# A change to a kernel

A Trainium2 kernel in raw Bass. Each change is traced through the code before it is run; then its result is given, and at the end why.

## The inputs

From the reference program:

~~~python
D_MODEL = 1024
BATCH = 1
SEQ = 512
DEPTH = 1
CHUNK = 64
Q_BLOCK = 128
FOX_HEADS = 8
FOX_HEAD_DIM = 64
FOX_WIDTH = FOX_HEADS * FOX_HEAD_DIM
DIFF_HEADS = 4
DIFF_HALF_DIM = 64
DIFF_HEAD_DIM = 2 * DIFF_HALF_DIM
DIFF_WIDTH = DIFF_HEADS * DIFF_HEAD_DIM
MIX_WIDTH = FOX_WIDTH + DIFF_WIDTH
IN_COLS = 3 * FOX_WIDTH + FOX_HEADS + 3 * DIFF_WIDTH
PEER_HEADS = 8
PEER_N_KEYS = 128
PEER_N_EXPERTS = PEER_N_KEYS * PEER_N_KEYS
PEER_HALF_DIM = 128
PEER_QUERY_DIM = 2 * PEER_HALF_DIM
PEER_TOPK = 16
PEER_TOKEN_BLOCK = 128
RMS_EPS = 1e-6
kernel_name = "hybrid_fox_diffattn_peer_block"
_drawn_inputs = setup_inputs
def setup_inputs(seed: int = 0) -> dict:
    key = jax.random.key(seed)
    ks = jax.random.split(key, 17)
    f32 = jnp.float32
    n = lambda k, shape, sc: jax.random.normal(k, shape, f32) * sc
    return {
        "x": n(ks[0], (BATCH, SEQ, D_MODEL), 1.0),
        "norm1_g": 1.0 + n(ks[1], (DEPTH, D_MODEL), 0.02),
        "w_in": n(ks[2], (DEPTH, D_MODEL, IN_COLS), D_MODEL ** -0.5),
        "b_f": 2.5 + n(ks[3], (DEPTH, FOX_HEADS), 0.5),
        "lambda_q1": n(ks[4], (DEPTH, DIFF_HALF_DIM), 0.1),
        "lambda_k1": n(ks[5], (DEPTH, DIFF_HALF_DIM), 0.1),
        "lambda_q2": n(ks[6], (DEPTH, DIFF_HALF_DIM), 0.1),
        "lambda_k2": n(ks[7], (DEPTH, DIFF_HALF_DIM), 0.1),
        "subln_g": 1.0 + n(ks[8], (DEPTH, DIFF_HEAD_DIM), 0.02),
        "w_out": n(ks[9], (DEPTH, MIX_WIDTH, D_MODEL), MIX_WIDTH ** -0.5),
        "norm2_g": 1.0 + n(ks[10], (DEPTH, D_MODEL), 0.02),
        "peer_w_q": n(ks[11], (DEPTH, D_MODEL, PEER_HEADS * PEER_QUERY_DIM), D_MODEL ** -0.5),
        "peer_sub_keys": n(ks[12], (DEPTH, PEER_HEADS, 2, PEER_N_KEYS, PEER_HALF_DIM), PEER_HALF_DIM ** -0.5),
        "peer_u": n(ks[13], (DEPTH, PEER_N_EXPERTS, D_MODEL), D_MODEL ** -0.5),
        "peer_v": n(ks[14], (DEPTH, PEER_N_EXPERTS, D_MODEL), 0.5),
        "final_g": 1.0 + n(ks[15], (D_MODEL,), 0.02),
    }
def setup_inputs(seed=0):
    import zlib
    import numpy as np
    out = dict(_drawn_inputs(seed))
    spreads = {}
    factors = {}
    for name, (base, spread) in spreads.items():
        noise = np.random.default_rng([zlib.crc32(name.encode()), seed]).standard_normal(out[name].shape)
        drawn = base * np.exp(spread * noise) if base else spread * noise
        out[name] = __import__('jax').numpy.asarray(drawn.astype(out[name].dtype))
    for name, factor in factors.items():
        out[name] = (out[name] * factor).astype(out[name].dtype)
    return out
~~~

## The kernel

This version passes the check below. Parts that the changes do not touch are left out, as marked.

~~~python
import math
from contextlib import ExitStack
import concourse.bass as bass
from concourse import mybir
F32 = mybir.dt.float32
I32 = mybir.dt.int32
U32 = mybir.dt.uint32
ALU = mybir.AluOpType
ACT = mybir.ActivationFunctionType
AX = mybir.AxisListType.X
P = 128
HALF_BANK = 256
BANK = 512
EPS = 1e-6
BIG = 1e30
HUGE = 3e38
LAMBDA_INIT = 0.8 - 0.6 * math.exp(-0.3 * 0)
GROUPS = [[0], [1, 2, 3]]
SEQ_TILES = 4
HOST_HEADS = 7
SHARE_ATTEND = [1.5, 2.2, 3.3, 4.4]
SHARE_ROWS = (3.6, 3.6)
SHARE_COLS = (1.0, 2.2)
EARLY_HEADS = 3
TURN_LAG, VALUES_LAG = 3, 4
JOINS = 3
COLS = 4
U_RING = 4
V_RING = 4
W_RING = 2
EARLY_PLACES = 6
EARLY_SLABS = 18
FORE_PLACES = 4
WARM_UPS = 12
S_RING = 6
LATE_HEADS = 4
LATE_EVERY = 5
BEHIND = 2
FOX = 512
def weight_slabs(w_in, w_out, peer_w_q, heads):
    def rows(a):
        return a.reshape(-1, P, a.shape[1]).transpose(1, 0, 2).reshape(P, -1)
    starts = [base + c for base in (0, FOX, 2 * FOX, 3 * FOX + heads, 4 * FOX + heads, 5 * FOX + heads)
              for c in range(0, FOX, HALF_BANK)]
    d = w_out.shape[0]
    return ([rows(w_in[:, c:c + HALF_BANK]) for c in starts]
            + [rows(w_out[r:r + BANK, c:c + BANK]) for r in range(0, d, BANK) for c in range(0, d, BANK)]
            + [rows(peer_w_q[:, c:c + HALF_BANK]) for c in range(0, peer_w_q.shape[1], HALF_BANK)]
            + [rows(w_in[:, 3 * FOX:3 * FOX + heads])])
def build(nc, x, x_cols, gain_cols, first_halves, slabs, f_cols, b_f, lambda_q1, lambda_k1, lambda_q2, lambda_k2, subln_g,
          norm2_g, sub_cols, peer_u, peer_v, peer_uv, final_g, out):
    _, SEQ, D = x.shape
    KC = D // P
    FH = b_f.shape[1]
    HD = lambda_q1.shape[1]
    DH = subln_g.shape[1]
    NDH = D // 2 // DH
    FW = FH * HD
    TILES = SEQ // P
    K1 = P
    PH = sub_cols.shape[1] // (2 * P)
    TOPK = 16
    SLAB = HALF_BANK
    CHUNK = 64
    slopes = [2.0 ** (-8.0 * (i + 1) / NDH) for i in range(NDH)]
    HEADS = TILES * PH
# ... lines 67 to 72 left out
    N_IN, N_OUT = len(in_kinds), (D // BANK) ** 2
    VALUE_SLABS = [s for s in range(len(in_kinds)) if in_kinds[s][0] == "vb"]
    ITEMS = FH + NDH
    MAPS = FH + 2 * NDH
    def maps_of(item):
        return [item] if item < FH else [FH + 2 * (item - FH), FH + 2 * (item - FH) + 1]
    def item_of(m):
        return m if m < FH else FH + (m - FH) // 2
    def items_of(half):
        return range(FH) if half == 0 else range(FH, ITEMS)
    def run_of(g, half):
        return [(t, it) for t in GROUPS[g] for it in items_of(half)]
    def steps_of(g, half):
        return len(run_of(g, half)) + VALUES_LAG
    def at_step(g, half, step):
        run = run_of(g, half)
        return run[step] if 0 <= step < len(run) else None
# ... lines 90 to 95 left out
    def joined_no(t, item):
        return NDH * t + item - FH
    def parts_of(g, s):
        return list(range(len(GROUPS[g]))) if in_rows(g, s) else [0, 1]
    def turned(g, s):
        return len(GROUPS[g]) == 1 and in_kinds[s][0] not in ("va", "vb")
    def in_rows(g, s):
        return in_kinds[s][0] in ("va", "vb") or turned(g, s)
    def projections(g, lo, hi):
        ps = []
        for s in range(lo, hi):
            ps += [("project", g, s, q) for q in parts_of(g, s)]
            if s > 0 and turned(g, s - 1) and s > lo:
                ps += [("turn", g, s - 1)]
        assert not turned(g, hi - 1)
        return ps
# ... lines 112 to 126 left out
    def woven(a, b):
        def placed(ps):
            total, at, out = sum(share(p) for p in ps), 0.0, []
            for p in ps:
                at += share(p)
                out.append((at / total, p))
            return out
        return [p for _, p in sorted(placed(a) + placed(b), key=lambda x: x[0])]
# ... lines 135 to 145 left out
        def over(t, half):
            return len(items_of(half)) * (tiles.index(t) + 1) - 1 + VALUES_LAG
# ... lines 148 to 189 left out
    GRP = TOPK // COLS
    SLOTS = HOST_HEADS * GRP
    GAPS = 2 * COLS + 1
# ... lines 193 to 195 left out
    AFTER = [[] for _ in range(SLOTS * GAPS)]
# ... lines 197 to 203 left out
    HOSTED_PIECES = BEFORE + [p for ps in AFTER for p in ps]
    g_late = len(GROUPS) - 1
    LATE_PE, LATE_ACT = {}, {}
# ... lines 207 to 212 left out
    ORDER = HOSTED_PIECES + [LATE_PE[k] for k in sorted(LATE_PE)]
    MM = []
# ... lines 215 to 242 left out
    MM_HOSTED = mm_no[("keys", PH - LATE_HEADS - 1, GROUPS[-1][-1])] + 1
# ... lines 244 to 248 left out
    def mm_done(name):
        return mm_no[name] + 1
    ON_SCALAR = ("factors", "project", "turn", "mixT", "hT", "query", "keys")
    with ExitStack() as ctx:
        def sb(name, shape, dt=F32):
            return ctx.enter_context(nc.sbuf_tensor(name, shape, dt))
        def sem(name):
            return ctx.enter_context(nc.semaphore(name))
# ... lines 257 to 346 left out
        MAP_SLABS = [EARLY_SLABS + 2, EARLY_SLABS + 3]
# ... lines 348 to 351 left out
        def halves_of(m):
            return [m[:, k * 2 * D:(k + 1) * 2 * D] for k in range(2)]
        row_mem = [m for flat in (v_flat, map_mem) for m in halves_of(flat)]
        row_mem += [store[:, 0:PH * 2 * K1], mix_mem[:, :]]
        FREE_ROWS = len(row_mem)
        row_mem += [m for flat in (ur_flat, vr_flat) for m in halves_of(flat)]
        RING = len(row_mem)
        row_mem += [m for flat in (w_flat, act_mem) for m in halves_of(flat)]
        FULL_RING = len(row_mem)
        FULL_FROM = LATE_EVERY * LATE_HEADS * COLS + FULL_RING
        place_rows, places = {}, []
# ... lines 363 to 371 left out
        def bank(name):
            return ctx.enter_context(nc.psum_tensor(name, [P, BANK], F32))
# ... lines 374 to 415 left out
        gexp_done = sem("gexp_done")
        gneg_done = sem("gneg_done")
        u_in = [sem(f"u_in{i}") for i in range(U_RING)]
        v_in = [sem(f"v_in{i}") for i in range(V_RING)]
        row_in = [sem(f"row_in{i}") for i in range(FULL_RING)]
        dot_done = sem("dot_done")
        gelu_done = sem("gelu_done")
        coef_done = sem("coef_done")
        diag_done = sem("diag_done")
        v_used = sem("v_used")
        acc_drained = sem("acc_drained")
        fin_step = sem("fin_step")
        fin_root = sem("fin_root")
        last_made = sem("last_made")
        last_squared = sem("last_squared")
        last_scaled = sem("last_scaled")
        hn_ready = sem("hn_ready")
        out_done = sem("out_done")
        def bank_of(n):
            return (mm if n < MM_HOSTED else mm[0:2] + [sc_b[0]])[n % len(mm)]
        def emptied(name):
            scalar = name[0] in ON_SCALAR
            count = sum((u[0] in ON_SCALAR) == scalar for u in MM[:mm_no[name] + 1])
            return (mm_copied if scalar else mm_drained), count
        FORE_SLABS = slab_order.index((1, N_IN // 2 - 1)) + 1
# ... lines 441 to 448 left out
        def slab_place(n):
            earlier = [m for m in range(n) if slab_places[m] == slab_places[n]]
            return slab_places[n], earlier[-1] if earlier else -1
        def slab_count(n):
            return 1 + (slab_count(slab_place(n)[1]) if slab_place(n)[1] >= 0 else 0)
        def slab_view(n, sl):
            w = slab_mem[slab_place(n)[0]]
            if N_IN <= sl < N_IN + N_OUT:
                return w.rearrange("p (c n) -> p c n", n=BANK)
            return w.rearrange("p (c n) -> p c n", c=KC)
        HOSTED = HOST_HEADS * TOPK
        def row_place(n, c):
            i = TOPK * n + c - HOSTED
            return places[i], place_rows[places[i]].index(i) + 1
        def u_row(n, c):
            return row_mem[row_place(n, c)[0]][:, 0:D]
        def v_row(n, c):
            return row_mem[row_place(n, c)[0]][:, D:2 * D]
        def by_row(n, c):
            return GRP * n + GRP - 2 + c - (GRP - 2) * COLS + 1
        def group_at(k):
            return k // GRP, k // GRP % 2, k % GRP * COLS
        def pieces_in(n, grp, gap):
            return AFTER[(n * GRP + grp) * GAPS + gap]
        TK = 22
        TK_IDX = 21
        PARTS = 9
        UNITS = (TOPK << 8, 1 << 8)
        assert UNITS[1] >= K1
        FIN = 3
# ... lines 479 to 481 left out
        def _(sp):
            sp.dma_start(gain_c[:, :], gain_cols).then_inc(g1_in, 16)
            sp.dma_start(xs[:, :], x_cols[0]).then_inc(xt_in, 16)
            def load_slab(n):
                g, sl = slab_order[n]
                place, before = slab_place(n)
                if before >= 0:
                    sp.wait_ge(mm_full, slab_last_use[slab_order[before]] + 1)
                elif n in MAP_SLABS:
                    sp.wait_ge(pv_done, ITEMS)
                sp.dma_start(slab_mem[place], slabs[sl]).then_inc(slab_in[place], 16)
            mid = KC * SLAB // 2
            sp.dma_start(slab_mem[0][:, 0:mid], first_halves[0]).then_inc(first_slab, 16)
# ... lines 495 to 519 left out
            for t in range(TILES - 1):
# ... lines 521 to 524 left out
                sp.dma_start(out[0, t * P:(t + 1) * P, :], fin[:, :]).then_inc(out_done, 16)
            sp.wait_ge(fin_step, FIN * TILES)
            sp.dma_start(out[0, SEQ - P:SEQ, BANK:D], fin[:, BANK:D]).then_inc(out_done, 16)
            sp.wait_ge(last_scaled, 1)
            sp.dma_start(out[0, SEQ - P:SEQ, 0:BANK], fin[:, 0:BANK]).then_inc(out_done, 16)
            sp.wait_ge(out_done, 16 * (TILES + 2))
        @block.gpsimd
        def _(pool):
# ... lines 533 to 535 left out
            for side, unit in enumerate(UNITS):
                nc.gpsimd.iota(place_tags[:, side, :].bitcast(I32), pattern=[[unit, TOPK]], base=0, channel_multiplier=0).then_inc(pool_const, 1)
                nc.gpsimd.memset(place_bits[:, side, :].bitcast(I32), (TOPK - 1) * unit).then_inc(pool_const, 1)
            pool.wait_ge(pool_const, 7)
            nc.gpsimd.affine_select(out=ident[:, :], in_=ident[:, :], compare_op=ALU.not_equal, fill=1.0,
                                    base=0, pattern=[[-1, P]], channel_multiplier=1).then_inc(pool_const, 1)
            nc.gpsimd.affine_select(out=causal[:, SEQ - P:SEQ], in_=causal[:, SEQ - P:SEQ], compare_op=ALU.is_ge, fill=-BIG,
                                    base=0, pattern=[[-1, P]], channel_multiplier=1).then_inc(pool_const, 1)
            def gather_u(n, c):
                if n or c >= U_RING:
                    pool.wait_ge(dot_done, TOPK * n + c + 1 - U_RING)
                nc.gpsimd.indirect_dma_start(
                    out=u_ring[:, c % U_RING, :], out_offset=None, in_=peer_u[0],
                    in_offset=bass.IndirectOffsetOnAxis(ap=eidx[n % 3][:, c:c + 1], axis=0)).then_inc(u_in[c % U_RING], 16)
            def gather_v(n, c):
                if n or c >= V_RING:
                    pool.wait_ge(v_used, TOPK * n + c + 1 - V_RING)
                nc.gpsimd.indirect_dma_start(
                    out=v_ring[:, c % V_RING, :], out_offset=None, in_=peer_v[0],
                    in_offset=bass.IndirectOffsetOnAxis(ap=eidx[n % 3][:, c:c + 1], axis=0)).then_inc(v_in[c % V_RING], 16)
            def gather_row(n, c):
                place, lap = row_place(n, c)
                if lap > 1:
                    pool.wait_ge(v_used, HOSTED + place_rows[place][lap - 2] + 1)
                elif place == 0:
                    pool.wait_ge(pv_done, len(item_list))
                elif place == FREE_ROWS - 1:
                    pool.wait_ge(mm_full, mm_done(("mixT", TILES - 1, 1)))
                elif place == FREE_ROWS:
                    pool.wait_ge(dot_done, HOSTED)
                elif place == FREE_ROWS + 2:
                    pool.wait_ge(v_used, HOSTED)
                elif place == RING:
                    pool.wait_ge(mm_full, len(MM))
                nc.gpsimd.indirect_dma_start(
                    out=row_mem[place], out_offset=None, in_=peer_uv,
                    in_offset=bass.IndirectOffsetOnAxis(ap=eidx[n % 3][:, c:c + 1], axis=0)).then_inc(row_in[place], 16)
            def numbers_of(n):
                pool.wait_ge(topk_step, TK * n + TK_IDX)
            numbers_of(0)
            for c in range(COLS):
                if c == 2:
                    pool.wait_ge(mm_full, mm_done(("query", 0, 2)))
                gather_u(0, c)
            for n in range(HOST_HEADS):
# ... lines 581 to 603 left out
            def mm_bank(name):
                n = mm_no[name]
                if n >= len(mm):
                    pe.wait_ge(*emptied(MM[n - len(mm)]))
                return bank_of(n)
            def transposes(name, src):
                b = mm_bank(name)
                for j in range(4):
                    last = nc.tensor.transpose(b[:, j * P:(j + 1) * P], src(j), ident[:, :])
                last.then_inc(mm_full, 1)
            def slab(g, sl):
                n = slab_order.index((g, sl))
                pe.wait_ge(slab_in[slab_place(n)[0]], 16 * slab_count(n))
                return slab_view(n, sl)
            def rows_out(name, j, w):
                bk = mm_bank(name)
                for c in range(KC):
                    if name[1:3] == (0, 0) and c % 4 == 0:
                        pe.wait_ge(xt_ready, c // 4 + 1)
                        if c:
                            pe.wait_ge(slab_in[0], 16)
                        else:
                            pe.wait_ge(first_slab, 16)
                    last = nc.tensor.matmul(bk[:, 0:SLAB], (qT if name[0] == "query" else actT)[:, c, j * P:(j + 1) * P], w[:, c, :],
                                            start=(c == 0), stop=(c == KC - 1))
                last.then_inc(mm_full, 1)
            def cols_out(name, n, w, q):
                bk = mm_bank(name)
                for c in range(KC):
                    last = nc.tensor.matmul(bk[:, 0:n], w[:, c, q * P:(q + 1) * P], actT[:, c, 0:n],
                                            start=(c == 0), stop=(c == KC - 1))
                last.then_inc(mm_full, 1)
            def first_query():
                w = slab(0, N_IN + N_OUT)
                bks = [mm_bank(("query", 0, c2)) for c2 in range(2)]
                for hf in range(2):
                    pe.wait_ge(*emptied(("hT", 0, hf)))
                    for c2 in range(2):
                        for c in range(4 * hf, 4 * hf + 4):
                            last = nc.tensor.matmul(bks[c2][:, 0:P], w[:, c, c2 * P:(c2 + 1) * P], qT[:, c, 0:P],
                                                    start=(c == 0), stop=(c == KC - 1))
                        if hf:
                            last.then_inc(mm_full, 1)
            def turn(name, at):
                bk = mm_bank(name)
                for q in range(2):
                    last = nc.tensor.transpose(bk[:, q * P:(q + 1) * P], staged[:, at, q * P:(q + 1) * P], ident[:, :])
                last.then_inc(mm_full, 1)
# ... lines 652 to 738 left out
            def attend(g, half, step):
                if step == 0 and (g, half) == (0, 1):
                    pe.wait_ge(*emptied(("turn", 0, VALUE_SLABS[0] - 1)))
                elif step == 0:
                    pe.wait_ge(*emptied(("project", g, N_IN // 2 * (half + 1) - 1, len(GROUPS[g]) - 1)))
                if half == 0:
                    scores(g, half, step)
                    turned_map(g, half, step)
                else:
                    turned_map(g, half, step)
                    scores(g, half, step)
                values(g, half, step)
# ... lines 751 to 847 left out
        def _(act):
            asked = [0]
            given = [0]
            def mm_wait(name):
                act.wait_ge(mm_full, mm_done(name))
                return bank_of(mm_no[name])
            def four(b):
                return b[:, :].rearrange("p (c n) -> p c n", c=4)
            def root(dst, src, scale, count=None):
                asked[0] += 1
                given[0] += 1
                act.wait_ge(norm_ask, asked[0])
                nc.scalar.activation(dst, src, ACT.Sqrt, scale=scale, bias=eps[:, 0:1]).then_inc(act_norm, 1)
            def norm_rows(kind, t, st):
                nc.scalar.activation(xs[:, :] if t else hn[:, :], h[:, t, :], ACT.Square,
                                     accum_out=stat[:, st:st + 1]).then_inc(squared, 1)
                act.wait_ge(squared, squares[(kind, t)])
                nc.scalar.activation(stat[:, st + 1:st + 2], stat[:, st:st + 1], ACT.Sqrt, scale=1.0 / D,
                                     bias=eps[:, 0:1]).then_inc(act_norm, 1)
                given[0] += 1
            def query_scale(knd, ch):
                return HD ** -0.5 if knd == "qa" else -(HD ** -0.5) / slopes[ch - KC // 2]
# ... lines 870 to 1028 left out
            def gate_exp(n):
                act.wait_ge(topk_step, TK * n + TK_IDX)
                nc.scalar.activation(gneg[:, :], top_v[:, 0:1], ACT.Copy, scale=-1.0).then_inc(gneg_done, 1)
                if n > 1:
                    act.wait_ge(coef_done, GRP * (n - 1))
                act.wait_ge(gneg_done, n + 1)
                nc.scalar.activation(gexp[:, n % 2, :], top_v[:, :], ACT.Exp, bias=gneg[:, 0:1], accum_out=gsum[:, 0:1]).then_inc(gexp_done, 1)
            def gelu(n, par, g0):
                act.wait_ge(dot_done, TOPK * n + g0 + COLS)
                nc.scalar.activation(gel[:, par, g0:g0 + COLS], hid[:, par, g0:g0 + COLS], ACT.Gelu).then_inc(gelu_done, 1)
            def peer_group(n, par, g0):
                gelu(n, par, g0)
                act.wait_ge(coef_done, GRP * n + g0 // COLS + 1)
                for c in range(COLS):
                    act.wait_ge(v_used, TOPK * n + g0 + c + 1 - COLS)
                    nc.scalar.activation(diag[:, c, :], ident[:, :], ACT.Copy,
                                         scale=coef[:, par, g0 + c:g0 + c + 1]).then_inc(diag_done, 1)
            def peer_last(n, par, g0):
                for c in range(g0, g0 + COLS):
                    act.wait_ge(dot_done, TOPK * n + c + 1)
                    nc.scalar.activation(gel[:, par, c:c + 1], hid[:, par, c:c + 1], ACT.Gelu).then_inc(gelu_done, 1)
                    act.wait_ge(coef_done, by_row(n, c))
                    act.wait_ge(v_used, TOPK * n + c + 1 - COLS)
                    nc.scalar.activation(diag[:, c - g0, :], ident[:, :], ACT.Copy,
                                         scale=coef[:, par, c:c + 1]).then_inc(diag_done, 1)
            def fin_last(t):
                nc.scalar.activation(stat[:, 7:8], eps[:, :], ACT.Sqrt)
                act.wait_ge(v_used, PH * TOPK * TILES)
                for half in range(2):
                    if half:
                        act.wait_ge(last_made, 1)
                    nc.scalar.activation(xs[:, half * BANK:(half + 1) * BANK], acc[half][:, :], ACT.Square,
                                         accum_out=stat[:, 8 + half:9 + half]).then_inc(last_squared, 1)
                act.wait_ge(fin_step, FIN * t + 1)
                nc.scalar.activation(stat[:, 7:8], stat[:, 10:11], ACT.Sqrt, scale=1.0 / D, bias=eps[:, 0:1]).then_inc(fin_root, 1)
                act.wait_ge(fin_step, FIN * t + 2)
                nc.scalar.activation(fin[:, 0:BANK], fin[:, 0:BANK], ACT.Copy, scale=fin_inv[:, 0:1]).then_inc(last_scaled, 1)
            def fin_rt(t):
                act.wait_ge(fin_step, FIN * t + 1)
                nc.scalar.activation(stat[:, 7:8], stat[:, 6:7], ACT.Sqrt, scale=1.0 / D, bias=eps[:, 0:1]).then_inc(fin_root, 1)
# ... lines 1069 to 1100 left out
        def _(dve):
# ... lines 1102 to 1104 left out
            def link(ins):
                chain[0] += 1
                ins.then_inc(dve_chain, 1)
                dve.wait_ge(dve_chain, chain[0])
            def from_act(ins, steps=1):
                ins.then_inc(norm_ask, 1)
                rooted[0] += steps
                dve.wait_ge(act_norm, rooted[0])
            def mm_wait(name):
                dve.wait_ge(mm_full, mm_done(name))
                return bank_of(mm_no[name])
            def four(b):
                return b[:, :].rearrange("p (c n) -> p c n", c=4)
            def half_of(odd):
                return ident[0:FH, 0:FH].rearrange("p (a b) -> p a b", b=2)[:, :, odd]
            def norm_root():
                rooted[0] += 1
                dve.wait_ge(act_norm, rooted[0])
            def piece(kind, *p):
# ... lines 1124 to 1128 left out
                elif kind == "squares":
# ... lines 1130 to 1133 left out
                    nc.vector.tensor_tensor_reduce(out=fin[:, :], in0=h[:, t, :], in1=h[:, t, :], scale=1.0, scalar=0.0,
                                                   op0=ALU.mult, op1=ALU.add, accum_out=stat1[:, t - 1:t]).then_inc(squares_made, 1)
                elif kind == "factors":
                    norm_root()
                    link(nc.vector.reciprocal(stat1[:, 2 * later:3 * later], stat1[:, later:2 * later]))
                    nc.vector.memset(ones_block, 1.0)
                    for t in range(later):
                        nc.vector.tensor_scalar(factor_diag[:, t * P:(t + 1) * P], ident[:, :], stat1[:, 2 * later + t:2 * later + t + 1],
                                                None, ALU.mult).then_inc(factors_ready, 1)
                elif kind == "forget":
                    g, = p
# ... lines 1145 to 1147 left out
                    if g == 0:
                        dve.wait_ge(rstd_ready, 1)
                        nc.vector.tensor_scalar(f_rows[:, :], bk[:, 0:FH], rstd1[:, 0:1], None, ALU.mult).then_inc(mm_drained, 1)
                        bk = mm_wait(("fturn", 0))
                    nc.vector.tensor_scalar(z_f[:, 0:n], bk[0:FH, 0:n], bf[:, 0:1], None, ALU.add).then_inc(mm_drained, 1)
                    dve.wait_ge(*emptied(("forget", g) if g else ("fturn", 0)))
                    from_act(nc.vector.scalar_tensor_tensor(out=e_f[:, 0:n], in0=z_f[:, 0:n], scalar=-1.0, in1=z_f[:, 0:n],
# ... lines 1155 to 1160 left out
                    for lo in (0, HD):
                        nc.vector.tensor_scalar(caug[lo:lo + FH, t0:t0 + n], c_all[:, t0:t0 + n], -1.0, None, ALU.mult).then_inc(c_ready, 1)
                    dve.wait_ge(c_ready, 2 * (g + 1))
                elif kind == "selq" and p[0] == 0:
# ... lines 1165 to 1186 left out
                elif kind == "mix":
# ... lines 1188 to 1199 left out
                    nc.vector.tensor_tensor(out=mix[:, FW:D].rearrange("p (a n) -> p a n", a=NDH),
                                            in0=o_b[:, :].rearrange("p (a n) -> p a n", a=NDH),
                                            in1=own.unsqueeze(2).broadcast_to([P, NDH, DH]), op=ALU.mult).then_inc(o_drained, 1)
                elif kind == "outproj":
                    g, sl, t = p
# ... lines 1205 to 1207 left out
                    hs = h[:, t, sl % 2 * BANK:(sl % 2 + 1) * BANK]
                    nc.vector.tensor_tensor(out=hs, in0=bk[:, :], in1=hs, op=ALU.add).then_inc(mm_drained, 1)
                elif kind == "norm2":
                    g, t = p
# ... lines 1212 to 1217 left out
                elif kind == "query" and p == (1, 1):
                    norm_root()
                    first, end = GROUPS[1][0], GROUPS[1][-1] + 1
                    nc.vector.reciprocal(rstd2[:, first:end], stat2[:, TILES + first:TILES + end]).then_inc(rstd2_ready, 1)
                    dve.wait_ge(rstd2_ready, 2)
            def attend(g, half, step):
                if at_step(g, half, step):
                    t, it = at_step(g, half, step)
                    nk = P * (t + 1)
                    for m in maps_of(it):
# ... lines 1228 to 1233 left out
                        nc.vector.tensor_tensor_reduce(out=s_maps[:, k % S_RING, 0:nk], in0=sc_b[k % len(sc_b)][:, 0:nk],
                                                       in1=strip[:, SEQ - nk:SEQ], scale=scale, scalar=HUGE,
                                                       op0=ALU.add, op1=ALU.min, accum_out=negmax[t % 2][:, m:m + 1]).then_inc(sc_drained, 1)
                if half == 0 and at_step(g, half, step - VALUES_LAG):
                    t, it = at_step(g, half, step - VALUES_LAG)
                    if it == FH - 1:
# ... lines 1240 to 1243 left out
                        nc.vector.tensor_tensor(out=mix[:, 0:FW].rearrange("p (a n) -> p a n", a=FH),
                                                in0=o_b[:, :].rearrange("p (a n) -> p a n", a=FH),
                                                in1=rinv[t % 2][:, 0:FH].unsqueeze(2).broadcast_to([P, FH, HD]),
                                                op=ALU.mult).then_inc(o_drained, 1)
            def after_topk(n, k):
                dve.wait_ge(topk_step, TK * n + k)
            def topk_first(n, par):
                dve.wait_ge(*emptied(("keys", n % PH, n // PH)))
                def after(k):
                    after_topk(n, k)
                s1 = [key_sc[:, n, 0:K1], key_sc[:, n, K1:2 * K1]]
                for q in range(2):
                    nc.vector.max(tk_v[:, q, 0:8], s1[q]).then_inc(topk_step, 1)
                for q in range(2):
                    after(q + 1)
                    nc.vector.match_replace(tk_w[:, q, :], tk_v[:, q, 0:8], s1[q], -HUGE).then_inc(topk_step, 1)
                for q in range(2):
                    nc.vector.max_index(tk_i[:, q, 0:8], tk_v[:, q, 0:8], s1[q]).then_inc(topk_step, 1)
                for q in range(2):
                    after(q + 3)
                    nc.vector.max(tk_v[:, q, 8:16], tk_w[:, q, :]).then_inc(topk_step, 1)
                for q in range(2):
                    after(q + 7)
                    nc.vector.max_index(tk_i[:, q, 8:16], tk_v[:, q, 8:16], tk_w[:, q, :]).then_inc(topk_step, 1)
                nc.vector.tensor_tensor(out=cand[:, :, :], in0=tk_v[:, 0, :].unsqueeze(2).broadcast_to([P, TOPK, TOPK]),
                                        in1=tk_v[:, 1, :].unsqueeze(1).broadcast_to([P, TOPK, TOPK]),
                                        op=ALU.add).then_inc(topk_step, 1)
            def topk_second(n, par, part):
                def after(k):
                    after_topk(n, k)
                cf = cand[:, :, :].rearrange("p a b -> p (a b)")
                wf_ = cand_w[:, :, :].rearrange("p a b -> p (a b)")
                if part == 0:
                    after(11)
                    nc.vector.max(top_v[:, 0:8], cf).then_inc(topk_step, 1)
                elif part == 1:
                    after(12)
                    nc.vector.match_replace(wf_, top_v[:, 0:8], cf, -HUGE).then_inc(topk_step, 1)
                    nc.vector.max_index(top_p[:, 0:8], top_v[:, 0:8], cf).then_inc(topk_step, 1)
                elif part == 2:
                    after(13)
                    nc.vector.max(top_v[:, 8:16], wf_).then_inc(topk_step, 1)
                elif part == 3:
                    after(15)
                    nc.vector.max_index(top_p[:, 8:16], top_v[:, 8:16], wf_).then_inc(topk_step, 1)
                elif part == 4:
                    nc.vector.tensor_tensor(out=tk_i[:, :, :], in0=tk_i[:, :, :], in1=place_tags[:, :, :], op=ALU.bitwise_or).then_inc(topk_step, 1)
                    after(16)
                    nc.vector.scalar_tensor_tensor(out=top_hl[:, :, :], in0=top_p[:, :].unsqueeze(1).broadcast_to([P, 2, TOPK]), scalar=8,
                                                   in1=place_bits[:, :, :], op0=ALU.logical_shift_left, op1=ALU.bitwise_and).then_inc(topk_step, 1)
                elif part == 5:
                    after(18)
                    nc.vector.tensor_tensor(out=onehot[:, :, :].bitcast(U32).rearrange("p (a b) c -> p a b c", a=2),
                                            in0=top_hl[:, :, :].unsqueeze(3).broadcast_to([P, 2, TOPK, TOPK]),
                                            in1=tk_i[:, :, :].unsqueeze(2).broadcast_to([P, 2, TOPK, TOPK]),
                                            op=ALU.bitwise_xor).then_inc(topk_step, 1)
                elif part == 6:
                    after(19)
                    nc.vector.tensor_reduce(picked[:, :, :].rearrange("p a b -> p (a b)"), onehot[:, :, :].bitcast(U32), AX, ALU.min).then_inc(topk_step, 1)
                elif part == 7:
                    after(20)
                    if n >= 3:
                        dve.wait_ge(v_used, TOPK * (n - 2))
                    nc.vector.scalar_tensor_tensor(out=eidx[n % 3][:, :], in0=picked[:, 0, :], scalar=float(K1), in1=picked[:, 1, :],
                                                   op0=ALU.mult, op1=ALU.add).then_inc(topk_step, 1)
            def topk_gates(n, par):
                dve.wait_ge(gexp_done, n + 1)
                nc.vector.reciprocal(gate_inv[:, par:par + 1], gsum[:, :]).then_inc(topk_step, 1)
                after_topk(n, 22)
            def dot(n, par, c):
                dve.wait_ge(u_in[c % U_RING], 16 * (TOPK // U_RING) * n + 16 * (c // U_RING + 1))
                nc.vector.tensor_tensor_reduce(out=u_ring[:, c % U_RING, :], in0=u_ring[:, c % U_RING, :], in1=hn[:, :],
                                               scale=1.0, scalar=0.0, op0=ALU.mult, op1=ALU.add,
                                               accum_out=hid[:, par, c:c + 1]).then_inc(dot_done, 1)
            def row_dot(n, par, c):
                place, lap = row_place(n, c)
                dve.wait_ge(row_in[place], 16 * lap)
                nc.vector.tensor_tensor_reduce(out=u_row(n, c), in0=u_row(n, c), in1=hn[:, :],
                                               scale=1.0, scalar=0.0, op0=ALU.mult, op1=ALU.add,
                                               accum_out=hid[:, par, c:c + 1]).then_inc(dot_done, 1)
            def last_rows(n, par, g0):
                for c in range(g0, g0 + COLS):
                    place, lap = row_place(n, c)
                    dve.wait_ge(row_in[place], 16 * lap)
                    nc.vector.tensor_tensor_reduce(out=u_row(n, c), in0=u_row(n, c), in1=hn[:, :],
                                                   scale=1.0, scalar=0.0, op0=ALU.mult, op1=ALU.add,
                                                   accum_out=hid[:, par, c:c + 1]).then_inc(dot_done, 1)
                    dve.wait_ge(gelu_done, by_row(n, c))
                    nc.vector.scalar_tensor_tensor(out=coef[:, par, c:c + 1], in0=gel[:, par, c:c + 1], scalar=gate_inv[:, par:par + 1],
                                                   in1=gexp[:, par, c:c + 1], op0=ALU.mult, op1=ALU.mult).then_inc(coef_done, 1)
            def coefs(n, par, g0):
                dve.wait_ge(gelu_done, GRP * n + g0 // COLS + 1)
                nc.vector.scalar_tensor_tensor(out=coef[:, par, g0:g0 + COLS], in0=gel[:, par, g0:g0 + COLS], scalar=gate_inv[:, par:par + 1],
                                               in1=gexp[:, par, g0:g0 + COLS], op0=ALU.mult, op1=ALU.mult).then_inc(coef_done, 1)
            def add_row(n, par, c):
                dve.wait_ge(v_in[c % V_RING], 16 * (TOPK // V_RING) * n + 16 * (c // V_RING + 1))
                dve.wait_ge(coef_done, GRP * n + c // COLS + 1)
                if n or c:
                    dve.wait_ge(v_used, TOPK * n + c)
                ht = h[:, n // PH, :]
                nc.vector.scalar_tensor_tensor(out=ht, in0=v_ring[:, c % V_RING, :], scalar=coef[:, par, c:c + 1], in1=ht,
                                               op0=ALU.mult, op1=ALU.add).then_inc(v_used, 1)
            def hn_tile(t):
                ht = h[:, t, :] if isinstance(t, int) else h[:, bass.ds(t, 1), :].rearrange("p a n -> p (a n)")
                rt = rstd2[:, t:t + 1] if isinstance(t, int) else rstd2[:, bass.ds(t, 1)]
                nc.vector.scalar_tensor_tensor(out=hn[:, :], in0=ht, scalar=rt, in1=g2b[:, :], op0=ALU.mult, op1=ALU.mult).then_inc(hn_ready, 1)
                dve.wait_ge(hn_ready, t + 1)
            def fin_last(t):
                dve.wait_ge(v_used, PH * TOPK * TILES)
                dve.nop(nofuse=True)
                dve.wait_ge(out_done, 16 * TILES)
                dve.nop(nofuse=True)
                for half in (1, 0):
                    cols = slice(half * BANK, (half + 1) * BANK)
                    if half == 0:
                        dve.wait_ge(last_squared, 1)
                    nc.vector.tensor_tensor(out=fin[:, cols], in0=acc[half][:, :], in1=gfb[:, cols], op=ALU.mult).then_inc(last_made, 1)
                dve.wait_ge(last_squared, 2)
                nc.vector.tensor_tensor(out=stat[:, 10:11], in0=stat[:, 8:9], in1=stat[:, 9:10], op=ALU.add).then_inc(fin_step, 1)
                dve.wait_ge(fin_root, t + 1)
                nc.vector.reciprocal(fin_inv[:, :], stat[:, 7:8]).then_inc(fin_step, 1)
                dve.wait_ge(fin_step, FIN * t + 2)
                dve.wait_ge(last_made, 2)
                nc.vector.tensor_scalar(fin[:, BANK:D], fin[:, BANK:D], fin_inv[:, 0:1], None, ALU.mult).then_inc(fin_step, 1)
            def fin_tile(t):
                dve.wait_ge(v_used, PH * TOPK * (t + 1))
                dve.nop(nofuse=True)
                dve.wait_ge(out_done, 16 * (t + 1))
                dve.nop(nofuse=True)
                for half in range(2):
                    cols = slice(half * BANK, (half + 1) * BANK)
                    ht = h[:, t, cols] if isinstance(t, int) else h[:, bass.ds(t, 1), cols].rearrange("p a n -> p (a n)")
                    nc.vector.tensor_tensor(out=fin[:, cols], in0=acc[half][:, :], in1=ht, op=ALU.add).then_inc(acc_drained, 1)
                dve.wait_ge(acc_drained, 2 * t + 2)
                nc.vector.tensor_tensor_reduce(out=xs[:, :], in0=fin[:, :], in1=fin[:, :], scale=1.0, scalar=0.0,
                                               op0=ALU.mult, op1=ALU.add, accum_out=stat[:, 6:7]).then_inc(fin_step, 1)
                dve.wait_ge(fin_root, t + 1)
                nc.vector.reciprocal(fin_inv[:, :], stat[:, 7:8]).then_inc(fin_step, 1)
                dve.wait_ge(fin_step, FIN * t + 2)
                nc.vector.scalar_tensor_tensor(out=fin[:, :], in0=fin[:, :], scalar=fin_inv[:, 0:1], in1=gfb[:, :],
                                               op0=ALU.mult, op1=ALU.mult).then_inc(fin_step, 1)
            nc.vector.memset(map_mem[:, 0:P], 0.0).then_inc(zeros_ready, 1)
            nc.vector.memset(ones[:, :], 1.0)
# ... lines 1387 to 1392 left out
            for hf in range(2):
                nc.vector.tensor_tensor(out=actT[:, 4 * hf:4 * hf + 4, 0:P],
                                        in0=xs[:, hf * BANK:(hf + 1) * BANK].rearrange("p (c n) -> p c n", c=4),
                                        in1=g1c[:, 4 * hf:4 * hf + 4].unsqueeze(2).broadcast_to([P, 4, P]),
                                        op=ALU.mult).then_inc(xt_ready, 1)
            dve.wait_ge(pool_const, 9)
            for lo in (0, HD):
# ... lines 1400 to 1407 left out
            def topk_all(n, par):
                topk_first(n, par)
                for part in range(PARTS):
                    topk_second(n, par, part)
            def next_head(n, par, grp):
                if grp == 0:
                    if n == 0:
                        topk_gates(n, par)
                    topk_first(n + 1, 1 - par)
                elif grp == 1:
                    for part in range(PARTS):
                        topk_second(n + 1, 1 - par, part)
                elif grp == 3:
                    topk_gates(n + 1, 1 - par)
            def later_cols():
                dve.wait_ge(cols_in, 16 * later)
                dve.wait_ge(*emptied(("factors",)))
                rows = factor_rows.rearrange("p (t n) -> p t n", t=later)
                for c in range(KC):
                    nc.vector.scalar_tensor_tensor(out=actT[:, c, :].rearrange("p (t n) -> p t n", t=later),
                                                   in0=v_all[:, 1:TILES, c * P:(c + 1) * P], scalar=g1c[:, c:c + 1], in1=rows,
                                                   op0=ALU.mult, op1=ALU.mult).then_inc(cols_ready, 1)
            hn_tile(0)
            topk_all(0, 0)
# ... lines 1432 to 1451 left out
            for n in range(HOST_HEADS, HEADS):
                t, par = n // PH, n % 2
                if n % PH == 0:
                    hn_tile(t)
                for grp in range(GRP):
                    if n == HEADS - 1 and grp >= GRP - 2:
                        last_rows(n, par, grp * COLS)
                        continue
                    if n == HOST_HEADS and grp == 0:
                        for k in range(GRP * HOST_HEADS - BEHIND, GRP * HOST_HEADS):
                            behind = group_at(k)
                            coefs(*behind)
                            for c in range(COLS):
                                if k == GRP * HOST_HEADS - BEHIND:
                                    row_dot(n, par, c)
                                add_row(behind[0], behind[1], behind[2] + c)
                    else:
                        for c in range(grp * COLS, grp * COLS + COLS):
                            row_dot(n, par, c)
                    coefs(n, par, grp * COLS)
                    if n % PH == 0 and grp == 0:
                        fin_tile(t - 1)
                    if grp == 0 and n + 1 < HEADS:
                        if n == HOST_HEADS:
                            topk_first(n + 1, 1 - par)
                        for part in range(PARTS):
                            topk_second(n + 1, 1 - par, part)
                    elif grp == 3:
                        if n + 1 < HEADS:
                            topk_gates(n + 1, 1 - par)
                        if n + 2 < HEADS:
                            topk_first(n + 2, par)
            fin_last(TILES - 1)
_TABLES = ('peer_u', 'peer_v')
_INS = ['x', 'x_cols', 'gain_cols', 'first_halves', 'slabs', 'f_cols', 'b_f', 'lambda_q1', 'lambda_k1', 'lambda_q2', 'lambda_k2', 'subln_g',
        'norm2_g', 'sub_cols', 'peer_u', 'peer_v', 'peer_uv', 'final_g']
def kernel(**inputs):
# ... lines 1489 to 1503 left out
    for name in _INS:
        a = _np.ascontiguousarray(given[name])
        arrays[f"in_{name}_dram"] = a
        args.append(nc.dram_tensor(f"in_{name}_dram", a.shape, _mybir.dt.from_np(a.dtype), kind="ExternalInput").ap())
    shape = inputs['x'].shape
    args.append(nc.dram_tensor("out_0_dram", shape, _mybir.dt.from_np(_np.dtype('float32')), kind="ExternalOutput").ap())
# ... lines 1510 to 1513 left out
~~~

## The check

Each version is built for the chip and then run in the instruction-level simulator with its race detector on. The run must end, and the outputs must be finite and agree with the reference within bounds. A version can fail by a data race, a semaphore race, a deadlock, NaN or inf, wrong values, a read of memory that it has not written, or a refusal by the build. The simulator fills memory that was never written with NaN and refuses most reads of bytes that still belong to an earlier tile.

## Change 1, to the kernel above

~~~diff
--- before.py
+++ after.py
@@ -422,6 +422,7 @@
         gelu_done = sem("gelu_done")
         coef_done = sem("coef_done")
         diag_done = sem("diag_done")
+        added = sem("added")
         v_used = sem("v_used")
         acc_drained = sem("acc_drained")
         fin_step = sem("fin_step")
@@ -549,14 +550,14 @@
                     in_offset=bass.IndirectOffsetOnAxis(ap=eidx[n % 3][:, c:c + 1], axis=0)).then_inc(u_in[c % U_RING], 16)
             def gather_v(n, c):
                 if n or c >= V_RING:
-                    pool.wait_ge(v_used, TOPK * n + c + 1 - V_RING)
+                    pool.wait_ge(added, TOPK * n + c + 1 - V_RING)
                 nc.gpsimd.indirect_dma_start(
                     out=v_ring[:, c % V_RING, :], out_offset=None, in_=peer_v[0],
                     in_offset=bass.IndirectOffsetOnAxis(ap=eidx[n % 3][:, c:c + 1], axis=0)).then_inc(v_in[c % V_RING], 16)
             def gather_row(n, c):
                 place, lap = row_place(n, c)
                 if lap > 1:
-                    pool.wait_ge(v_used, HOSTED + place_rows[place][lap - 2] + 1)
+                    pool.wait_ge(v_used, place_rows[place][lap - 2] + 1)
                 elif place == 0:
                     pool.wait_ge(pv_done, len(item_list))
                 elif place == FREE_ROWS - 1:
@@ -564,7 +565,7 @@
                 elif place == FREE_ROWS:
                     pool.wait_ge(dot_done, HOSTED)
                 elif place == FREE_ROWS + 2:
-                    pool.wait_ge(v_used, HOSTED)
+                    pool.wait_ge(added, HOSTED)
                 elif place == RING:
                     pool.wait_ge(mm_full, len(MM))
                 nc.gpsimd.indirect_dma_start(
@@ -1040,7 +1041,8 @@
                 gelu(n, par, g0)
                 act.wait_ge(coef_done, GRP * n + g0 // COLS + 1)
                 for c in range(COLS):
-                    act.wait_ge(v_used, TOPK * n + g0 + c + 1 - COLS)
+                    if TOPK * n + g0 + c >= HOSTED + COLS:
+                        act.wait_ge(v_used, TOPK * n + g0 + c + 1 - COLS - HOSTED)
                     nc.scalar.activation(diag[:, c, :], ident[:, :], ACT.Copy,
                                          scale=coef[:, par, g0 + c:g0 + c + 1]).then_inc(diag_done, 1)
             def peer_last(n, par, g0):
@@ -1048,12 +1050,12 @@
                     act.wait_ge(dot_done, TOPK * n + c + 1)
                     nc.scalar.activation(gel[:, par, c:c + 1], hid[:, par, c:c + 1], ACT.Gelu).then_inc(gelu_done, 1)
                     act.wait_ge(coef_done, by_row(n, c))
-                    act.wait_ge(v_used, TOPK * n + c + 1 - COLS)
+                    act.wait_ge(v_used, TOPK * n + c + 1 - COLS - HOSTED)
                     nc.scalar.activation(diag[:, c - g0, :], ident[:, :], ACT.Copy,
                                          scale=coef[:, par, c:c + 1]).then_inc(diag_done, 1)
             def fin_last(t):
                 nc.scalar.activation(stat[:, 7:8], eps[:, :], ACT.Sqrt)
-                act.wait_ge(v_used, PH * TOPK * TILES)
+                act.wait_ge(v_used, PH * TOPK * TILES - HOSTED)
                 for half in range(2):
                     if half:
                         act.wait_ge(last_made, 1)
@@ -1303,7 +1305,10 @@
                 elif part == 7:
                     after(20)
                     if n >= 3:
-                        dve.wait_ge(v_used, TOPK * (n - 2))
+                        if n - 2 <= HOST_HEADS:
+                            dve.wait_ge(added, TOPK * (n - 2))
+                        else:
+                            dve.wait_ge(v_used, TOPK * (n - 2) - HOSTED)
                     nc.vector.scalar_tensor_tensor(out=eidx[n % 3][:, :], in0=picked[:, 0, :], scalar=float(K1), in1=picked[:, 1, :],
                                                    op0=ALU.mult, op1=ALU.add).then_inc(topk_step, 1)
             def topk_gates(n, par):
@@ -1339,17 +1344,17 @@
                 dve.wait_ge(v_in[c % V_RING], 16 * (TOPK // V_RING) * n + 16 * (c // V_RING + 1))
                 dve.wait_ge(coef_done, GRP * n + c // COLS + 1)
                 if n or c:
-                    dve.wait_ge(v_used, TOPK * n + c)
+                    dve.wait_ge(added, TOPK * n + c)
                 ht = h[:, n // PH, :]
                 nc.vector.scalar_tensor_tensor(out=ht, in0=v_ring[:, c % V_RING, :], scalar=coef[:, par, c:c + 1], in1=ht,
-                                               op0=ALU.mult, op1=ALU.add).then_inc(v_used, 1)
+                                               op0=ALU.mult, op1=ALU.add).then_inc(added, 1)
             def hn_tile(t):
                 ht = h[:, t, :] if isinstance(t, int) else h[:, bass.ds(t, 1), :].rearrange("p a n -> p (a n)")
                 rt = rstd2[:, t:t + 1] if isinstance(t, int) else rstd2[:, bass.ds(t, 1)]
                 nc.vector.scalar_tensor_tensor(out=hn[:, :], in0=ht, scalar=rt, in1=g2b[:, :], op0=ALU.mult, op1=ALU.mult).then_inc(hn_ready, 1)
                 dve.wait_ge(hn_ready, t + 1)
             def fin_last(t):
-                dve.wait_ge(v_used, PH * TOPK * TILES)
+                dve.wait_ge(v_used, PH * TOPK * TILES - HOSTED)
                 dve.nop(nofuse=True)
                 dve.wait_ge(out_done, 16 * TILES)
                 dve.nop(nofuse=True)
@@ -1366,7 +1371,9 @@
                 dve.wait_ge(last_made, 2)
                 nc.vector.tensor_scalar(fin[:, BANK:D], fin[:, BANK:D], fin_inv[:, 0:1], None, ALU.mult).then_inc(fin_step, 1)
             def fin_tile(t):
-                dve.wait_ge(v_used, PH * TOPK * (t + 1))
+                if t == 0:
+                    dve.wait_ge(added, HOSTED)
+                dve.wait_ge(v_used, PH * TOPK * (t + 1) - HOSTED)
                 dve.nop(nofuse=True)
                 dve.wait_ge(out_done, 16 * (t + 1))
                 dve.nop(nofuse=True)
@@ -1458,22 +1465,28 @@
                         last_rows(n, par, grp * COLS)
                         continue
                     if n == HOST_HEADS and grp == 0:
-                        for k in range(GRP * HOST_HEADS - BEHIND, GRP * HOST_HEADS):
-                            behind = group_at(k)
-                            coefs(*behind)
-                            for c in range(COLS):
-                                if k == GRP * HOST_HEADS - BEHIND:
-                                    row_dot(n, par, c)
-                                add_row(behind[0], behind[1], behind[2] + c)
+                        behind = [group_at(k) for k in range(GRP * HOST_HEADS - BEHIND, GRP * HOST_HEADS)]
+                        coefs(*behind[0])
+                        for c in range(COLS):
+                            row_dot(n, par, c)
+                            add_row(behind[0][0], behind[0][1], behind[0][2] + c)
+                            if c == 0:
+                                topk_first(n + 1, 1 - par)
+                            for part in ((), (0, 1), (2, 3, 4), (5, 6))[c]:
+                                topk_second(n + 1, 1 - par, part)
+                        coefs(*behind[1])
+                        coefs(n, par, 0)
+                        for part in range(7, PARTS):
+                            topk_second(n + 1, 1 - par, part)
+                        for c in range(COLS):
+                            add_row(behind[1][0], behind[1][1], behind[1][2] + c)
                     else:
                         for c in range(grp * COLS, grp * COLS + COLS):
                             row_dot(n, par, c)
-                    coefs(n, par, grp * COLS)
+                        coefs(n, par, grp * COLS)
                     if n % PH == 0 and grp == 0:
                         fin_tile(t - 1)
-                    if grp == 0 and n + 1 < HEADS:
-                        if n == HOST_HEADS:
-                            topk_first(n + 1, 1 - par)
+                    if grp == 0 and HOST_HEADS < n < HEADS - 1:
                         for part in range(PARTS):
                             topk_second(n + 1, 1 - par, part)
                     elif grp == 3:
~~~

### Trace

1. The hunks in order.
 - A new semaphore `added`.
 - `gather_v` waits on `added` instead of `v_used`.
 - `gather_row` drops `HOSTED` from its lap wait; place `FREE_ROWS + 2` waits on `added`.
 - `peer_group`, `peer_last` and ACT's `fin_last` subtract `HOSTED`, and the first `COLS` diagonals have no wait.
 - `topk_second` part 7 chooses between the two semaphores.
 - `add_row` waits on and increments `added`.
 - DVE's `fin_last` and `fin_tile` take new counts; `fin_tile(0)` also waits for `added`.
 - In the DVE loop, head 7's group 0 is rewoven with `topk_first(8)`, `topk_second(8)` and an early `coefs(n, par, 0)`. Later `topk_second` calls are guarded by `HOST_HEADS < n < HEADS - 1`.

2. Constants: `HOST_HEADS` = 7, `TOPK` = 16, so `HOSTED` = 112. GRP = 4. PH is 8 and HEADS 32. Formerly `v_used` counted 112 `add_row` steps on DVE and then 25 * 16 = 400 increments from PE, 512 in all. Now `added` ends at 112 and `v_used` at 400. PE's increment stands in left-out lines, but the old total `PH * TOPK * TILES` = 512 fixes it at one per row.

3. Can different increments meet one wait? `added` is raised only by `add_row`, on DVE, each step behind `dve.wait_ge(added, TOPK * n + c)`. No remaining printed line raises `v_used`, so its source is PE alone. The split is needed, because `coefs(n, par, 0)` now precedes the last four `add_row` calls and PE may start head 7 while DVE still adds. With one shared semaphore the counts would mix; with two they do not.

4. Counts in `gather_row`. Row index i is `TOPK * n + c - 112`, from 0; the reuse wait is `place_rows[place][lap - 2] + 1`, which is PE's count once that row has been used. The first row gives `v_used >= 1`, formerly 113. Does this also cover DVE's in-place write of the u half? PE's row follows its diagonal, which follows `coef_done`, then `gelu_done`, then `dot_done`, so yes. Place 8 (`FREE_ROWS + 2`, the v ring) waits for `added >= 112`, the last reader of `v_ring`. Place 9 follows it on the same queue.

5. Diagonals. In head 7, group 0 the indices are 112..115, below `HOSTED + COLS` = 116, so there is no wait; these are the first writes of `diag[:, 0..3]` by the printed code. At 116 the wait is 116 + 1 - 4 - 112 = 1, the use of slot 0; at 119 it is 4. In `peer_last` with n = 31, c = 8: 496 + 8 + 1 - 4 - 112 = 389, that is rows 0..388, and row 504 - 4 = 500 is PE's row 388. Exact. Whether `diag` shares bytes with something older is in a left-out line.

6. Part 7 for `eidx[n % 3]`. Trip n = 3: `added >= 16`, head 0 finished. n = 8: n - 2 = 6, `added >= 96`, heads 0..5; slot 2 last held head 5. DVE has by then issued 108 adds, so it is met. n = 9: `added >= 112`, head 6 finished, slot 0. n = 10: `v_used >= 128 - 112` = 16, head 7, slot 1. n = 31: 464 - 112 = 352. No off-by-one.

7. The rewoven block. `group_at(26)` is (6, 0, 8) and `group_at(27)` is (6, 0, 12). The order is: coefs 27th, row_dot 0, add 104, `topk_first(8)`, row_dot 1, add 105, parts 0-1, row_dot 2, add 106, parts 2-4, row_dot 3, add 107, parts 5-6, coefs 28th, coefs 29th, parts 7-8, adds 108..111. Parts 0..8 each run once. The order of the three `coefs` calls is unchanged, so `coef_done` counts still mean the same groups.

8. Does `topk_first(8)` hang, being earlier? It waits for `emptied(("keys", 0, 1))`, an ACT copy. `MM_HOSTED` puts keys of heads 0..3 among the hosted pieces, and ACT's waits there on DVE, for dots among others, are for work that DVE issued before this block. The placement of these pieces is left out; nothing printed makes that copy depend on head 7's dots or adds.

9. Does `coefs(7, 1, 0)` hang? It needs `gelu_done >= 29`; that gelu needs `dot_done >= 116`, and all four row dots are issued. Those need rows in places that the left-out `places` list assigns; by the visible list the first six are free of the v ring, so `added >= 112` is not needed yet. If the Pool queue put `gather_v(6, 12..15)` before the rows, it would wait for up to `added >= 108`, while row_dot 1 comes after add 104 only. The old loop interleaved row_dot c and add c identically, so the order of those two streams has not moved. Then adds 108..111 need `coef_done >= 28` (met) and `v_in`, whose gathers need at most 108 adds, all issued before.

10. ACT's `gate_exp(8)` needs topk step 22 * 8 + 21, from part 7, now after the 29th `coefs`; formerly too. Its `coef_done >= 28` protects `gexp[:, 0]`, read by the 28th coefs. No cycle appears.

11. Topk numbering: `topk_gates(7)` runs in `next_head(6, …, 3)`, ending with step 22 of head 7, before `topk_first(8)`. Eleven steps in first, ten in parts 0..7 (21), gates at 22. The gates of 8 come at group 3, after all parts. `top_v` is overwritten in part 0 of head 8; ACT's last read of it, `gate_exp(7)`, is closed by `gexp_done >= 8` inside `topk_gates(7)`. `gate_inv[:, 0]` is rewritten at group 3, after the 28th `coefs`.

12. `coef[:, 1, 0:4]` is written early; its former readers are the adds of head 5, and add 107 has waited for `added >= 107`. Pending adds 108..111 read `coef[:, 0, 12:16]`, another parity.

13. The end of tiles. `fin_tile(0)`: `added >= 112` covers `h[:, 0]`, and `v_used >= 128 - 112` = 16 covers `acc`. `fin_tile(1)`: 144; `fin_tile(2)`: 272; `fin_last`: 400, the total. The condition `HOST_HEADS < n < HEADS - 1` covers n = 8..30, as `n + 1 < HEADS` did apart from head 7, now done inline; the `elif grp == 3` is still reached by head 7.

14. PE may now write `acc` before adds 108..111 finish. Those touch `h`, `v_ring` and `coef`, not PSUM. PE's own guards on those banks, and any wait on `v_used` in left-out lines, cannot be read; the diff shows none altered. One more semaphore stays below the 256 on the core, of which some are reserved, on any visible count.

15. Weighing: every renumbered wait lands on the same event as before, and the new early `coefs` has its inputs. The riskiest new access is PE's head 7 work overlapping the last hosted adds; `.then_inc(added, 1)` together with `dve.wait_ge(added, HOSTED)` in `fin_tile` closes it. The forecast is a pass, with the left-out aliases of `diag` and `acc` as the residue.

Verdict before the run: it passes the check (chance of passing: 83 in 100).

### Result

The version passed the check. It also gave the right result on a Trainium2 chip.

## Why change 1 passed

A near version failed with a semaphore race:

~~~text
SemaphoreRace: Activation (I-6881) waits for semaphore $177 v_used >= 110, which can be met by DVE (I-9622) (incremented it to 110) and also by PE (I-4325) (incremented it to 111): on hardware the wait may pass after either.
~~~

From that version to this one (the hunks that bear on the fault; 7 others are left out):

~~~diff
--- before.py
+++ after.py
@@ -423,4 +423,5 @@
         coef_done = sem("coef_done")
         diag_done = sem("diag_done")
+        added = sem("added")
         v_used = sem("v_used")
         acc_drained = sem("acc_drained")
@@ -1041,5 +1042,6 @@
                 act.wait_ge(coef_done, GRP * n + g0 // COLS + 1)
                 for c in range(COLS):
-                    act.wait_ge(v_used, TOPK * n + g0 + c + 1 - COLS)
+                    if TOPK * n + g0 + c >= HOSTED + COLS:
+                        act.wait_ge(v_used, TOPK * n + g0 + c + 1 - COLS - HOSTED)
                     nc.scalar.activation(diag[:, c, :], ident[:, :], ACT.Copy,
                                          scale=coef[:, par, g0 + c:g0 + c + 1]).then_inc(diag_done, 1)
@@ -1340,8 +1345,8 @@
                 dve.wait_ge(coef_done, GRP * n + c // COLS + 1)
                 if n or c:
-                    dve.wait_ge(v_used, TOPK * n + c)
+                    dve.wait_ge(added, TOPK * n + c)
                 ht = h[:, n // PH, :]
                 nc.vector.scalar_tensor_tensor(out=ht, in0=v_ring[:, c % V_RING, :], scalar=coef[:, par, c:c + 1], in1=ht,
-                                               op0=ALU.mult, op1=ALU.add).then_inc(v_used, 1)
+                                               op0=ALU.mult, op1=ALU.add).then_inc(added, 1)
             def hn_tile(t):
                 ht = h[:, t, :] if isinstance(t, int) else h[:, bass.ds(t, 1), :].rearrange("p a n -> p (a n)")
@@ -1367,5 +1372,7 @@
                 nc.vector.tensor_scalar(fin[:, BANK:D], fin[:, BANK:D], fin_inv[:, 0:1], None, ALU.mult).then_inc(fin_step, 1)
             def fin_tile(t):
-                dve.wait_ge(v_used, PH * TOPK * (t + 1))
+                if t == 0:
+                    dve.wait_ge(added, HOSTED)
+                dve.wait_ge(v_used, PH * TOPK * (t + 1) - HOSTED)
                 dve.nop(nofuse=True)
                 dve.wait_ge(out_done, 16 * (t + 1))
@@ -1464,6 +1471,12 @@
                             row_dot(n, par, c)
                             add_row(behind[0][0], behind[0][1], behind[0][2] + c)
+                            if c == 0:
+                                topk_first(n + 1, 1 - par)
+                            for part in ((), (0, 1), (2, 3, 4), (5, 6))[c]:
+                                topk_second(n + 1, 1 - par, part)
                         coefs(*behind[1])
                         coefs(n, par, 0)
+                        for part in range(7, PARTS):
+                            topk_second(n + 1, 1 - par, part)
                         for c in range(COLS):
                             add_row(behind[1][0], behind[1][1], behind[1][2] + c)
~~~

The riskiest place is head 7, group 0. `coefs(n, par, 0)` now runs before the `add_row` calls for rows 108 to 111, so ACT and PE can start head 7 while DVE is still adding.

The near version already had that early `coefs`, but DVE's adds and PE's rows both raised `v_used`. ACT's old wait there was `TOPK * n + g0 + c + 1 - COLS`; for n = 7, c = 1 it is 112 + 1 + 1 - 4 = 110. DVE's row 109 raises the count to 110, and PE's increment (to 111 in the message) could meet the wait instead. That is the reported pair.

In the passing version `.then_inc(added, 1)` leaves `v_used` to PE, as far as the printed lines show. ACT's guard `if TOPK * n + g0 + c >= HOSTED + COLS` drops the wait for rows 112 to 115 and subtracts `HOSTED` from the rest.

`fin_tile(0)` joins both streams: `added` >= 112 and `v_used` >= 16. Before the change, head 7's first `coefs` followed all the adds, which kept the two incrementers apart.

The deciding rule is the message's: a wait must not be one that either of two unordered increments can meet.

The trace in hindsight. Step 3 decided it: "With one shared semaphore the counts would mix; with two they do not", which is what the near version's message reports. Steps 5, 6 and 13 carry the recount, and it holds: 389 for row 504, 352 for n = 31, 400 at the end.



Step 2 (PE's increment), step 4 (places), step 5 (bytes of `diag`), step 8 (ACT's hosted pieces), step 9 (Pool's order) and step 14 (PE's guards on `acc`) rested on left-out lines. The pass settles these for the simulator, and the chip's right result agrees.

To carry over. When a reordering lets two engines that raise one counting semaphore run at the same time, check each wait for a value either can reach; if they are split, recount every wait against its own stream and check that the final consumer is ordered after both.
